# A change to a kernel

A Trainium2 kernel in Tile for eight cores. Each change is traced through the code before it is run; then its result is given, and at the end why.

## The inputs

From the reference program:

~~~python
D_MODEL = 1024
BATCH = 1
SEQ = 256
DEPTH = 2
N_A_LAYERS = DEPTH // 2
N_B_LAYERS = DEPTH - N_A_LAYERS
HEAD_DIM = 64
N_HEADS = D_MODEL // HEAD_DIM
DECAY_LORA = 64
AAA_LORA = 64
GATE_LORA = 160
N_SHIFT_MIX = 6
GN_EPS = 64e-5
RMS_EPS = 1e-6
SB_BLOCK = 128
N_GROUPS = 4
EXPERTS_PER_GROUP = 4
N_EXPERTS = N_GROUPS * EXPERTS_PER_GROUP
TOP_K_INNER = 2
D_EXPERT = 256
kernel_name = "yoco_rwkv7_stickbreak_hmoe"
_drawn_inputs = setup_float32
def setup_float32(seed: int = 0) -> dict:
    key = jax.random.key(0)
    ks = iter(jax.random.split(key, 48))
    C, H, N = D_MODEL, N_HEADS, HEAD_DIM
    nA, nB = N_A_LAYERS, N_B_LAYERS
    G, E, NE, F = N_GROUPS, EXPERTS_PER_GROUP, N_EXPERTS, D_EXPERT
    def nrm(shape, scale):
        return jax.random.normal(next(ks), shape, jnp.float32) * scale
    def unif(shape, lo, hi):
        return jax.random.uniform(next(ks), shape, jnp.float32, lo, hi)
    return {
        "x": nrm((BATCH, SEQ, C), 1.0),
        "norm_mix": 1.0 + nrm((DEPTH, C), 0.02),
        "norm_ffn": 1.0 + nrm((DEPTH, C), 0.02),
        "norm_kv": 1.0 + nrm((C,), 0.02),
        "norm_final": 1.0 + nrm((C,), 0.02),
        "rw_mix": unif((nA, N_SHIFT_MIX, C), 0.0, 1.0),
        "rw_w_rkv": nrm((nA, 3, C, C), C ** -0.5),
        "rw_w0": unif((nA, C), -5.0, -1.0),
        "rw_w1": nrm((nA, C, DECAY_LORA), C ** -0.5),
        "rw_w2": nrm((nA, DECAY_LORA, C), 0.1 * DECAY_LORA ** -0.5),
        "rw_a0": nrm((nA, C), 0.1),
        "rw_a1": nrm((nA, C, AAA_LORA), C ** -0.5),
        "rw_a2": nrm((nA, AAA_LORA, C), 0.1 * AAA_LORA ** -0.5),
        "rw_g1": nrm((nA, C, GATE_LORA), C ** -0.5),
        "rw_g2": nrm((nA, GATE_LORA, C), GATE_LORA ** -0.5),
        "rw_k_k": 0.85 + nrm((nA, C), 0.05),
        "rw_k_a": 1.0 + nrm((nA, C), 0.05),
        "rw_r_k": nrm((nA, H, N), 0.1),
        "rw_lnx_w": 1.0 + nrm((nA, C), 0.02),
        "rw_lnx_b": nrm((nA, C), 0.02),
        "rw_w_out": nrm((nA, C, C), C ** -0.5),
        "w_kv": nrm((C, 2 * C), C ** -0.5),
        "sb_w_q": nrm((nB, C, C), C ** -0.5),
        "sb_w_out": nrm((nB, C, C), C ** -0.5),
        "moe_w_group": nrm((DEPTH, C, G), C ** -0.5),
        "moe_b_group": nrm((DEPTH, G), 0.01),
        "moe_w_inner": nrm((DEPTH, C, G, E), C ** -0.5),
        "moe_b_inner": nrm((DEPTH, G, E), 0.01),
        "moe_w_gate": nrm((DEPTH, NE, C, F), C ** -0.5),
        "moe_w_up": nrm((DEPTH, NE, C, F), C ** -0.5),
        "moe_w_down": nrm((DEPTH, NE, F, C), F ** -0.5),
    }
def setup_float32(seed=0):
    import zlib
    import numpy as np
    out = dict(_drawn_inputs(seed))
    spreads = {}
    factors = {'norm_kv': 3.517,
     'norm_final': 8.281,
     'rw_w1': 6.683,
     'rw_w2': 6.596,
     'rw_lnx_w': 2.965,
     'rw_lnx_b': 2.845,
     'moe_b_group': 3.046,
     'moe_b_inner': 7.629}
    for name, (base, spread) in spreads.items():
        noise = np.random.default_rng([zlib.crc32(name.encode()), seed]).standard_normal(out[name].shape)
        drawn = base * np.exp(spread * noise) if base else spread * noise
        out[name] = __import__('jax').numpy.asarray(drawn.astype(out[name].dtype))
    for name, factor in factors.items():
        out[name] = (out[name] * factor).astype(out[name].dtype)
    return out
def setup_inputs():
    return {k: jnp.asarray(v).astype(jnp.bfloat16) for k, v in setup_float32(0).items()}
~~~

## The kernel

This version passes the check below. Parts that the changes do not touch are left out, as marked.

~~~python
import math
import numpy as np
import ml_dtypes
import concourse.bass as bass
from concourse import mybir
BF = mybir.dt.bfloat16
F32 = mybir.dt.float32
U8 = mybir.dt.uint8
HF = mybir.dt.float16
AF = mybir.ActivationFunctionType
OP = mybir.AluOpType
AX = mybir.AxisListType
ET = mybir.EngineType
G8 = [list(range(8))]
ALL = ("core_a", "core_b", "hbm")
GRP = ("core_a", "core_b")
TAB_E = "exp_and_others"
TAB_L = "natural_log_exp_and_others"
def input_shard_spec():
    return {
        "rw_w_rkv": (None, None, None, ALL),
        "rw_w0": (None, ALL),
        "rw_w2": (None, None, ALL),
        "rw_a0": (None, ALL),
        "rw_a2": (None, None, ALL),
        "rw_g2": (None, None, ALL),
        "rw_k_k": (None, ALL),
        "rw_k_a": (None, ALL),
        "rw_r_k": (None, ALL, None),
        "rw_lnx_w": (None, ALL),
        "rw_lnx_b": (None, ALL),
        "sb_w_q": (None, None, ALL),
        "moe_w_inner": (None, None, GRP, None),
        "moe_b_inner": (None, GRP, None),
        "moe_w_gate": (None, GRP, None, "hbm"),
# ... lines 36 to 38 left out
def kernel(tc, ins, outs):
    nc = tc.nc
    act, dve, pool, pe, sp = nc.scalar, nc.vector, nc.gpsimd, nc.tensor, nc.sync
    pid = nc.partition_id()
    C0 = 0.5 * math.exp(-0.5)
    with tc.sbuf_pool(name="sb", bufs=1) as sb, tc.psum_pool(name="ps", bufs=1) as psp, \
            tc.manual_schedule(engines={ET.Activation, ET.PE, ET.DVE, ET.SP}):
        rw = tc.alloc_tile_pool(name="rw", bufs=1)
        cur = [sb]
        def T(shape, name, dt=BF):
            return cur[0].tile(shape, dt, name=name)
        turn = [0]
        def PS(dt=F32, k=None):
            if k is None:
                k = turn[0] % 8
                turn[0] += 1
            return psp.tile([128, 512 if dt == F32 else 1024], dt, name="bank%d" % k, tag="bank%d" % k)
        act.preload_act_table_set(TAB_L)
        P = np.arange(128)[:, None]
# ... lines 58 to 60 left out
        LV = (1, 2, 4, 8, 16, 32, 64)
# ... lines 62 to 83 left out
        xt = rw.tile([128, 2, 1024], BF, name="xt")
# ... lines 85 to 92 left out
        sp.dma_start(out=ch[:], in_=d_ch[:])
        sp.dma_start(out=cf[:], in_=d_cf[:])
        w1 = rw.tile([128, 8, 64], BF, name="w1")
        a1 = rw.tile([128, 8, 64], BF, name="a1")
        g1 = rw.tile([128, 8, 160], BF, name="g1")
        wrkv = rw.tile([128, 3, 8, 128], BF, name="wrkv")
        def load_rkv(n):
            sp.dma_start(out=wrkv[:, n], in_=ins["rw_w_rkv"][0, n].rearrange("(p j) n -> p j n", j=8))
        load_rkv(1)
        sp.dma_start(out=w1[:], in_=ins["rw_w1"][0].rearrange("(p j) n -> p j n", j=8))
        sp.dma_start(out=a1[:], in_=ins["rw_a1"][0].rearrange("(p j) n -> p j n", j=8))
        load_rkv(0)
        wa2 = T([128, 128], "wa2")
        sp.dma_start(out=wa2[0:64, :], in_=ins["rw_w2"][0])
        sp.dma_start(out=wa2[64:128, :], in_=ins["rw_a2"][0])
        cv = T([128, 8], "cv")
        for i, n in enumerate(["rw_w0", "rw_a0", "rw_k_k", "rw_k_a"]):
            sp.dma_start(out=cv[:, i:i + 1], in_=ins[n].rearrange("o c -> c o"))
        cbt = T([128, off], "cbt")
        sp.dma_start(out=cbt[:], in_=d_cb[:])
        load_rkv(2)
        cut = T([128, 5 * 128], "cut", U8)
        sp.dma_start(out=cut[:], in_=d_cu[:])
        sp.dma_start(out=g1[:], in_=ins["rw_g1"][0].rearrange("(p j) n -> p j n", j=8))
        g2a = T([128, 128], "g2a")
        g2b = T([32, 128], "g2b")
        sp.dma_start(out=g2a[:], in_=ins["rw_g2"][0, 0:128, :])
        sp.dma_start(out=g2b[:], in_=ins["rw_g2"][0, 128:160, :])
        for i, n in enumerate(["rw_lnx_w", "rw_lnx_b"]):
            sp.dma_start(out=cv[:, 4 + i:5 + i], in_=ins[n].rearrange("o c -> c o"))
        sp.dma_start(out=cv[:, 6:7], in_=ins["rw_r_k"].rearrange("o h (c u) -> (o h c) u", u=1))
        xo = T([32, 1024], "xo")
        sp.dma_start(out=xo[:], in_=x[0, bass.ds(pid * 32, 32), :])
        gffn = T([128, 2, 8], "gffn")
        sp.dma_start(out=gffn[:], in_=ins["norm_ffn"].rearrange("l (p j) -> p l j", j=8))
        wo = [T([128, 8, 1024], "wo0"), T([128, 8, 1024], "wo1")]
        sp.dma_start(out=wo[0][:], in_=ins["rw_w_out"][0].rearrange("(r p) c -> p r c", p=128))
        wg_ = T([128, 2, 32], "wg_")
        wi_ = T([128, 2, 32], "wi_")
        sp.dma_start(out=wg_[:], in_=ins["moe_w_group"].rearrange("l (p j) g -> p l (j g)", j=8))
        sp.dma_start(out=wi_[:], in_=ins["moe_w_inner"].rearrange("l (p j) o e -> p l (j o e)", j=8))
        brow = T([1, 2, 8], "brow")
        sp.dma_start(out=brow[:, :, 0:4], in_=ins["moe_b_group"].rearrange("(o l) g -> o l g", o=1))
        sp.dma_start(out=brow[:, :, 4:8], in_=ins["moe_b_inner"].rearrange("l o e -> o l e"))
        gkv = T([128, 8], "gkv")
        gfin = T([128, 8], "gfin")
        wgate = T([128, 2, 4, 8, 128], "wgate")
        wup = T([128, 2, 4, 8, 128], "wup")
        wdn = T([128, 2, 4, 1024], "wdn")
# ... lines 142 to 144 left out
        def load_moe(l):
            for e in range(4):
                sp.dma_start(out=wgate[:, l, e], in_=ins["moe_w_gate"][l, e].rearrange("(p j) f -> p j f", j=8))
                sp.dma_start(out=wup[:, l, e], in_=ins["moe_w_up"][l, e].rearrange("(p j) f -> p j f", j=8))
            sp.dma_start(out=wdn[:, l], in_=ins["moe_w_down"][l].rearrange("e f c -> f e c"))
        load_moe(0)
        sp.dma_start(out=gkv[:], in_=ins["norm_kv"].rearrange("(p j) -> p j", j=8))
        sp.dma_start(out=gfin[:], in_=ins["norm_final"].rearrange("(p j) -> p j", j=8))
        sp.dma_start(out=wq[:], in_=ins["sb_w_q"][0].rearrange("(p j) n -> p j n", j=8))
        wkvr = ins["w_kv"].rearrange("(p j) n -> p j n", j=8)
        sp.dma_start(out=wk[:], in_=wkvr[:, :, bass.ds(pid * 128, 128)])
        sp.dma_start(out=wv[:], in_=wkvr[:, :, bass.ds(pid * 128 + 1024, 128)])
        def C(n):
            o, w = where[n]
            return cbt[:, o:o + w]
        ident, bdh, bd64, ones1k = C("ident"), C("bdh"), C("bd64"), C("ones1k")
        ntri, mbias = C("ntri"), C("mbias")
        identh, cmat = ch[:, 0:128], ch[:, 128:256]
        m3 = cut[:, 256:640].rearrange("p (a s) -> p a s", a=3)
        mab = cut[:, 0:256].rearrange("p (a s) -> p a s", a=2)
# ... lines 165 to 175 left out
        pool.memset(ones1[:], 1.0)
        def v2(ap):
            return ap.rearrange("p (t s) -> p t s", t=2)
        cur[0] = rw
# ... lines 180 to 183 left out
        mhalf = T([128, 4], "mhalf", F32)
# ... lines 185 to 189 left out
        S1 = T([128, 128], "S1")
# ... lines 191 to 196 left out
        for m in LV:
# ... lines 198 to 202 left out
            else:
                pool.memset(Zs[m][:], 0.0)
        def dummy(bank, n, k=512):
            for _ in range(n):
                pe.matmul(bank[:, 0:k], lhsT=warm[:, 0:128], rhs=warm[:, 0:k], start=True, stop=True)
# ... lines 208 to 216 left out
        mixf = T([128, 6, 8], "mixf", F32)
# ... lines 218 to 228 left out
        hn = T([128, 8, 256], "hn", HF)
        xx = T([128, 8, 256], "xx", HF)
        place = {0: (0, 0), 2: (0, 1), 4: (0, 2), 5: (0, 3), 1: (1, 0), 3: (1, 1), 6: (1, 2), 7: (2, 0)}
        def tbank(j):
            b, o = place[j]
            return bt[b][:, o * 256:(o + 1) * 256]
# ... lines 235 to 238 left out
        for j in range(8):
# ... lines 240 to 243 left out
            if j == 0:
                wa1 = T([128, 8, 2, 64], "wa1")
                dve.tensor_copy(mixf[:], mixv[:])
        dve.tensor_copy(wa1[:, :, 0, :], w1[:])
        dve.tensor_copy(wa1[:, :, 1, :], a1[:])
        wa1q = T([128, 8, 2, 64], "wa1q", HF)
        g1q = T([128, 8, 160], "g1q", HF)
        wrq = T([128, 3, 8, 128], "wrq", HF)
        def bmix(n, w):
            return mixv[:, n, :].unsqueeze(2).to_broadcast([128, 8, w])
        pool.tensor_tensor(wrq[:, 1], wrkv[:, 1], bmix(1, 128), OP.mult)
        pool.tensor_tensor(wa1q[:, :, 0, :], w1[:], bmix(3, 64), OP.mult)
        pool.tensor_tensor(wa1q[:, :, 1, :], a1[:], bmix(4, 64), OP.mult)
        pool.tensor_tensor(wrq[:, 2], wrkv[:, 2], bmix(2, 128), OP.mult)
        pool.tensor_tensor(g1q[:], g1[:], bmix(5, 160), OP.mult)
        dve.tensor_scalar(xx[:, :, 0], hn[:, :, 0], -1.0, None, OP.mult)
        for a, b in ((0, 2), (2, 4), (4, 6), (6, 8)):
            dve.tensor_tensor(xx[:, a:b, 1:256], hn[:, a:b, 0:255], hn[:, a:b, 1:256], OP.subtract)
        def mix_r(js):
            for j in js:
                act.activation(wrq[:, 0, j, :], wrkv[:, 0, j, :], AF.Copy, scale=mixf[:, 0, j:j + 1])
        mix_r(range(5))
# ... lines 266 to 271 left out
        kk_, lw_, lb_, rk_ = cvf[:, 2:3], cvf[:, 4:5], cvf[:, 5:6], cvf[:, 6:7]
        def mm_hn(out, w):
            return [lambda j=j: pe.matmul(out, lhsT=w[:, j], rhs=hn[:, j, :], start=(j == 0), stop=False, skip_group_check=True) for j in range(8)]
        def mm_xx(out, w):
            return [lambda j=j: pe.matmul(out, lhsT=w[:, j], rhs=xx[:, j, :], start=False, stop=(j == 7), skip_group_check=True) for j in range(8)]
        def run(l, n=None):
            for _ in range(len(l) if n is None else min(n, len(l))):
                l.pop(0)()
        def flat(ap):
            return ap.rearrange("p j m c -> p j (m c)")
        pk, pwa, pr = PS(k=4), PS(k=5), PS(k=6)
# ... lines 283 to 308 left out
        rn = T([128, 4], "rn", F32)
        E1 = T([128, 2, 132], "E1", F32)
        E2 = T([128, 2, 132], "E2", F32)
        cbias = T([128, 2, 2], "cbias", F32)
        kh = T([128, 256], "kh", F32)
        dve.tensor_scalar(rn[:], pn[:, 0:4], 1e-24, None, OP.max)
        pool.tensor_tensor(rn[:], rn[:], mhalf[:], OP.pow)
        dve.tensor_scalar(kh[:], pk[:, 0:256], cvf[:, 9:10], None, OP.mult)
        for t in range(2):
            dve.tensor_tensor_scan(cz[:, t, 1:129], onesb[:], thw[:, t * 128:(t + 1) * 128], 0.0, OP.add, OP.add)
            dve.tensor_tensor(cbias[:, t, :], cz[:, t, 64:65].to_broadcast([128, 2]), cf[:, 2:4], OP.mult)
            act.activation(E1[:, t, 0:129], cz[:, t, 0:129], AF.Exp, scale=-C0, bias=cbias[:, t, 0:1])
            act.activation(E2[:, t, 0:129], cz[:, t, 0:129], AF.Exp, scale=C0, bias=cbias[:, t, 1:2])
        act.preload_act_table_set(TAB_L)
        km = T([128, 256], "km", F32)
        dve.tensor_scalar(km[:], tha[:], cvf[:, 3:4], cvf[:, 10:11], OP.mult, OP.add)
        k2 = T([128, 256], "k2", F32)
        for t in range(2):
            for h in range(2):
                pe.matmul(pn[64 * h:64 * h + 64, 256 + t * 128:256 + (t + 1) * 128],
                          lhsT=rn[:, t * 2 + h:t * 2 + h + 1].to_broadcast([128, 64]), rhs=identf[:], start=True, stop=True)
        bb = T([128, 256], "bb", F32)
        AR = T([128, 2, 2, 128], "AR")
        BT = T([128, 2, 128], "BT")
        KT = T([128, 2, 128], "KT")
        dve.tensor_tensor(kh[:], kh[:], pn[:, 256:512], OP.mult)
        run(mr_)
        dve.scalar_tensor_tensor(bb[:], tha[:], 1.0, kh[:], OP.add, OP.mult)
        run(mm_hn(pv[:, 0:256], wrkv[:, 2]))
        mv_ = mm_xx(pv[:, 0:256], wrq[:, 2])
        pab = [[PS(k=1), PS(k=2)], [PS(k=7), PS(k=0)]]
        for t in range(2):
# ... lines 341 to 343 left out
            for h in range(2):
                hs = slice(64 * h, 64 * h + 64)
                pe.matmul(pab[t][h][:, 0:128], lhsT=BT[hs, t, :], rhs=AR[hs, t, 0, :], start=True, stop=True)
        run(mv_)
        for t in range(2):
            for h in range(2):
                dve.copy_predicated(MMab[:, t, h], mab[:, 0], pab[t][h][:, 0:128])
        dve.tensor_tensor(k2[:], pk[:, 0:256], km[:], OP.mult)
        for t in range(2):
            c = slice(t * 128, (t + 1) * 128)
            dve.tensor_tensor(AR[:, t, 1, :], pr[:, c], E1[:, t, 1:129], OP.mult)
            if t == 0:
                dve.tensor_tensor(KT[:, t, :], k2[:, c], E2[:, t, 1:129], OP.mult)
        vT = T([128, 256], "vT", HF)
        act.copy(vT[:], pv[:, 0:256])
        pMr = [[None, None], [None, None]]
        rkk = T([128, 256], "rkk")
        def chunk_mats(t, h):
            hs = slice(64 * h, 64 * h + 64)
            b = pMr[t][h] = PS(k=(7, 0, 3, 6)[2 * t + h])
            pe.matmul(b[:, 0:128], lhsT=BT[hs, t, :], rhs=AR[hs, t, 1, :], start=True, stop=True)
            pe.matmul(b[:, 128:384], lhsT=KT[hs, t, :], rhs=AR[hs, t].rearrange("p a s -> p (a s)"), start=True, stop=True)
        def chunk_evac(t, h):
            dve.copy_predicated(MMr[:, t, h], m3, pMr[t][h][:, 0:384].rearrange("p (a s) -> p a s", a=3))
        pW, pWt = [PS(k=5), PS(k=1)], [PS(k=4), PS(k=2)]
        def W_(t, h):
            return pW[t][:, h * 128:(h + 1) * 128]
        def Wt_(t, h):
            return pWt[t][:, h * 128:(h + 1) * 128]
        def ev(ap, m):
            return ap.rearrange("p h (q u c) -> p h q u c", u=2, c=m)[:, :, :, 0, :]
        def ev1(ap, m):
            return ap.rearrange("p (q u c) -> p q u c", u=2, c=m)[:, :, 0, :]
# ... lines 377 to 382 left out
        ABK = T([128, 3, 128], "ABK")
        AMV = T([128, 2, 2, 128], "AMV")
        pg, pmv, ptr = [None, None], [None], [None]
        lg = []
        sg1 = T([128, 256], "sg1", HF)
        sg2 = T([32, 256], "sg2", HF)
        eg = T([128, 2, 256], "eg", F32)
        h0 = sb.tile([128, 8, 32], F32, name="h0")
        WT = T([128, 2, 2, 128], "WT")
        def sig(i, step):
            np_ = (128, 32)[i]
            o = eg[0:np_, i, :]
            if step == 0:
                act.activation(o, pg[i][0:np_, 0:256], AF.Exp, scale=-1.0)
            elif step == 1:
                act.activation(o, o, AF.Ln, bias=1.0)
            else:
                act.activation((sg1, sg2)[i][:], o, AF.Exp, scale=-1.0)
        def gap(li, t):
            if (li, t) == (0, 0):
                for tt in range(2):
                    pe.matmul(pvm[:, tt * 128:(tt + 1) * 128], lhsT=vT[:, tt * 128:(tt + 1) * 128], rhs=cmat, start=True, stop=True)
                chunk_mats(0, 0)
            if (li, t) == (0, 1):
                act.copy(Vc[:], v2(pvm[:, 0:256]))
                dve.tensor_tensor(KT[:, 1, :], k2[:, 128:256], E2[:, 1, 1:129], OP.mult)
                chunk_mats(0, 1)
            if (li, t) == (1, 0):
                dve.tensor_copy(cvf[:, 4:7], cv[:, 4:7])
                dve.scalar_tensor_tensor(rkk[:], pr[:, 0:256], rk_, k2[:], OP.mult, OP.mult)
                chunk_mats(1, 0)
            if (li, t) == (1, 1):
                chunk_evac(0, 0)
                chunk_mats(1, 1)
            if (li, t) == (2, 0):
                pg[0] = PS(k=7)
                lg.extend(mm_hn(pg[0][:, 0:256], g1[:, :, 0:128]) + mm_xx(pg[0][:, 0:256], g1q[:, :, 0:128]))
                run(lg, 3)
            if (li, t) == (2, 1):
                chunk_evac(0, 1)
                ptr[0] = PS(BF, k=0)
                pe.transpose(ptr[0][:, 0:128], AR[:, 1, 0, :], ident)
                pe.transpose(ptr[0][:, 128:256], BT[:, 0, :], ident)
                pe.transpose(ptr[0][:, 256:384], KT[:, 0, :], ident)
                run(lg, 2)
            if (li, t) == (3, 0):
                act.copy(ABK[:], ptr[0][:, 0:384].rearrange("p (a s) -> p a s", a=3))
                pool.tensor_copy(AMV[:, 1, :, 0:64], ABK[:, 0, :].rearrange("p (h j) -> p h j", h=2))
                run(lg, 3)
            if (li, t) == (3, 1):
                chunk_evac(1, 0)
                run(lg, 3)
            if (li, t) == (4, 0):
                run(lg, 3)
            if (li, t) == (4, 1):
                chunk_evac(1, 1)
                run(lg)
                pg[1] = PS(k=3)
                lg.extend(mm_hn(pg[1][0:32, 0:256], g1[:, :, 128:160]) + mm_xx(pg[1][0:32, 0:256], g1q[:, :, 128:160]))
            if (li, t) == (5, 0):
                sig(0, 0)
                pmv[0] = PS(k=6)
                for q in range(4):
                    pe.matmul(pmv[0][:, q * 64:(q + 1) * 64], lhsT=MMr[:, q // 2, q % 2, 1, :], rhs=Vc[:, q // 2, (q % 2) * 64:(q % 2) * 64 + 64], start=True, stop=True)
                run(lg, 2)
            if (li, t) == (5, 1):
                sig(0, 1)
                dve.tensor_copy(AMV[:, :, :, 64:128], pmv[0][:, 0:256].rearrange("p (t h i) -> p t h i", t=2, h=2))
                run(lg, 4)
            if (li, t) == (6, 0):
                run(lg, 4)
        for li, m in enumerate(LV):
            nb = 64 // m
            Z = Zs[m]
            wt = MMab if m == 1 else WT
            for t in range(2):
                wv_ = ev(pW[t][:, 0:256].rearrange("p (h s) -> p h s", h=2), m)
# ... lines 460 to 468 left out
                act.copy(WT[:, t], pWt[t][:, 0:256].rearrange("p (h s) -> p h s", h=2))
                gap(li, t)
        px, px1 = PS(k=0), PS(k=7)
        XU = T([128, 2, 2, 128], "XU")
        for h in range(2):
            pe.matmul(px[:, h * 64:(h + 1) * 64], lhsT=WT[:, 0, h, :], rhs=AMV[:, 0, h, 64:128], start=True, stop=True)
        for h in range(2):
            pe.matmul(px1[:, h * 128:(h + 1) * 128], lhsT=WT[:, 1, h, :], rhs=AMV[:, 1, h, :], start=True, stop=True)
        dve.tensor_copy(XU[:, 0, :, 64:128], px[:, 0:128].rearrange("p (h i) -> p h i", h=2))
        dve.tensor_copy(XU[:, 1], px1[:, 0:256].rearrange("p (h i) -> p h i", h=2))
        sig(0, 2)
        run(lg)
        ps1 = PS(k=6)
        for h in range(2):
            hs = slice(64 * h, 64 * h + 64)
            pe.matmul(ps1[hs, 0:64], lhsT=ABK[:, 2, hs], rhs=Vc[:, 0, hs], start=True, stop=False)
            pe.matmul(ps1[hs, 0:64], lhsT=ABK[:, 1, hs], rhs=XU[:, 0, h, 64:128], start=False, stop=True)
        pyr = PS(k=1)
        for h in range(2):
            hs = slice(64 * h, 64 * h + 64)
            pe.matmul(pyr[hs, 0:128], lhsT=XU[:, 1, h, 0:64], rhs=MMr[:, 1, h, 0, :], start=True, stop=True)
        for i in range(3):
            sig(1, i)
        sc = T([128, 1], "sc", F32)
        dve.tensor_tensor(sc[:], E1[:, 0, 128:129], E2[:, 1, 0:1], OP.mult)
        YR = T([128, 128], "YR")
        dve.tensor_tensor(YR[:], pyr[:, 0:128], AR[:, 1, 1, :], OP.add)
        for h in range(2):
            hs = slice(64 * h, 64 * h + 64)
            dve.tensor_scalar(S1[hs, hs], ps1[hs, 0:64], sc[hs, :], None, OP.mult)
        py = [PS(k=5), PS(k=4)]
        for t in range(2):
            for h in range(2):
                hs = slice(64 * h, 64 * h + 64)
                o = py[t][hs, 0:128]
                pe.matmul(o, lhsT=Vc[:, t, hs], rhs=MMr[:, t, h, 2, :], start=True, stop=False, skip_group_check=True)
                pe.matmul(o, lhsT=XU[:, t, h, 64:128], rhs=MMr[:, t, h, 0, :], start=False, stop=(t == 0), skip_group_check=True)
        pgs, psb = PS(k=2), PS(k=0)
        pe.matmul(pgs[:, 0:256], lhsT=g2a[:], rhs=sg1[:], start=True, stop=False)
        pe.matmul(psb[:, 0:256], lhsT=bdh, rhs=rkk[:], start=True, stop=True)
        wbk = PS(k=1)
# ... lines 510 to 517 left out
        y1 = T([128, 2, 128], "y1", F32)
        y2 = T([128, 2, 128], "y2", F32)
        yg = sb.tile([128, 8, 32], HF, name="yg")
        act.activation(ysq[:, 0], py[0][:, 0:128], AF.Square)
        act.activation(ysq[:, 1], py[1][:, 0:128], AF.Square)
        dve.tensor_tensor(q1[:], psb[:, 0:256], vT[:], OP.mult)
        pe.matmul(pgs[:, 0:256], lhsT=g2b[:], rhs=sg2[:], start=False, stop=True)
        dummy(wbk, 2, 256)
        for t in range(2):
            pe.matmul(pvr[t][:, 0:128], lhsT=bd64, rhs=ysq[:, t], start=True, stop=True)
        dve.tensor_scalar(G1[:], pgs[:, 0:256], lw_, None, OP.mult)
        for t in range(2):
            dve.tensor_tensor(y1[:, t], py[t][:, 0:128], G1[:, t * 128:(t + 1) * 128], OP.mult)
# ... lines 531 to 544 left out
        cur[0] = mp = tc.alloc_tile_pool(name="mp", bufs=1, reuse_waits="tile")
        def exchange(parts, **kw):
            with tc.collective(replica_groups=G8, shared_outs=[o for o, _ in parts], sems=len(parts)) as cc:
                incs = [cc.remote_dma_broadcast_einops(o, i, remote_sem=s, **kw) for s, (o, i) in zip(cc.sems, parts)]
                for s, inc, (o, _) in zip(cc.sems, incs, parts):
                    cc.wait_inc(s, inc, acquire=[o])
        wr = T([128, 2, 8, 8], "wr")
        pool.tensor_copy(wr[:, :, :, 0:4], wg_[:].rearrange("p l (j g) -> p l j g", g=4))
        pool.tensor_copy(wr[:, :, :, 4:8], wi_[:].rearrange("p l (j g) -> p l j g", g=4))
        def out_proj(src, w, hprev, name):
            rcv = T([128, 8, 32], "rcv" + name, HF)
            exchange([(rcv[:], src[:])], rearrange="R p S f -> S p R f")
            h = T([128, 8, 32], "h" + name, F32)
            for i in range(2):
                po = PS()
                for j in range(4 * i, 4 * i + 4):
                    for r in range(8):
                        pe.matmul(po[:, (j % 4) * 32:(j % 4 + 1) * 32], lhsT=w[:, r, :].rearrange("p (q j) -> p j q", j=8)[:, j, :],
                                  rhs=rcv[:, r, :], start=(r == 0), stop=(r == 7))
                dve.tensor_tensor(h[:, 4 * i:4 * i + 4], hprev[:, 4 * i:4 * i + 4], po[:, 0:128].rearrange("p (j t) -> p j t", j=4), OP.add)
            dummy(PS(), 2)
            return h
        def rms(h, gains, name, dt=HF):
            sq = T([128, 8, 32], "sq" + name)
            for i in range(2):
                act.activation(sq[:, 4 * i:4 * i + 4], h[:, 4 * i:4 * i + 4], AF.Square)
            if gains is not None:
                hg = T([128, 8, 32], "hg" + name, F32)
                dve.tensor_tensor(hg[:], h[:], gains.unsqueeze(2).to_broadcast([128, 8, 32]), OP.mult)
            else:
                hg = h
            pm = PS()
            for j in range(8):
                pe.matmul(pm[:, 0:32], lhsT=ones1k, rhs=sq[:, j, :], start=(j == 0), stop=(j == 7))
            dummy(PS(), 7)
            rstd = T([128, 32], "rstd" + name, F32)
            act.activation(rstd[:], pm[:, 0:32], AF.Ln, bias=eps_rms)
            act.activation(rstd[:], rstd[:], AF.Exp, scale=-0.5)
            z = T([128, 8, 32], "z" + name, dt)
            for i in range(2):
                dve.tensor_tensor(z[:, 4 * i:4 * i + 4], hg[:, 4 * i:4 * i + 4], rstd[:].unsqueeze(1).to_broadcast([128, 4, 32]), OP.mult)
            return z
        def gather(z, name):
            za = [T([128, 8, 4, 32], "za%d%s" % (i, name), HF) for i in range(2)]
            exchange([(za[i][:].rearrange("p r j t -> p r (j t)"), z[:, 4 * i:4 * i + 4, :].rearrange("p j t -> p (j t)")) for i in range(2)],
                     repeat="R p f -> S p R f")
            return lambda j: za[j // 4][:, :, j % 4, :]
        def moe(l, za, h, name):
            act.preload_act_table_set(TAB_E)
            lg = T([128, 2, 12], "lg" + name, F32)
            pool.memset(lg[:], -1e30)
            gu = [PS()]
            def gateup(e, js):
                for i, w in enumerate([wgate, wup]):
                    for j in js:
                        pe.matmul(gu[e][:, i * 256:(i + 1) * 256], lhsT=w[:, l, e, j, :], rhs=za(j),
                                  start=(i + j == 0), stop=(j == 7), skip_group_check=True)
            if l == 0:
                dve.tensor_copy(wo[1][0:1, 0, 0:1], za(7)[0:1, 0, 0:1])
                sp.dma_start(out=wo[1][:], in_=ins["sb_w_out"][0].rearrange("(r p) c -> p r c", p=128))
                load_moe(1)
            plt = PS()
            gateup(0, range(4))
            pe.matmul(plt[0:8, 0:256], lhsT=brow[:, l, :], rhs=ones1[:], start=True, stop=False)
            for j in range(8):
                pe.matmul(plt[0:8, 0:256], lhsT=wr[:, l, j, :], rhs=za(j), start=False, stop=(j == 7))
# ... lines 611 to 650 left out
            def gateu(e):
                ug[e] = mp.tile([128, 256], BF, name="ug", tag="ug", bufs=2)
                dve.tensor_tensor(ug[e][:], gu[e][:, 256:512], gb[:, e, :], OP.mult)
            def tanh(e):
                b = gu[e]
                th[e] = mp.tile([128, 256], BF, name="th", tag="th", bufs=2)
                act.activation(th[e][:], b[:, 0:256], AF.Tanh, scale=0.5)
            def silu(e):
                s1[e] = mp.tile([128, 256], BF, name="s1", tag="s1", bufs=2)
                dve.scalar_tensor_tensor(s1[e][:], th[e][:], 1.0, gu[e][:, 0:256], OP.add, OP.mult)
            def gated(e):
                dve.tensor_tensor(hh[:, e, :], s1[e][:], ug[e][:], OP.mult)
            tanh(0)
            tanh(1)
            silu(0)
            silu(1)
            gu.append(PS())
            gateup(2, range(8))
            for e2 in range(2):
                pgb = PS()
                for ee_ in range(2):
                    e = e2 * 2 + ee_
                    for t in range(2):
                        pe.matmul(pgb[:, ee_ * 256 + t * 128:ee_ * 256 + (t + 1) * 128],
                                  lhsT=gate[:, t, e:e + 1].to_broadcast([128, 128]), rhs=ident, start=True, stop=True)
                act.copy(gb[:, 2 * e2:2 * e2 + 2, :], pgb[:].rearrange("p (a s) -> p a s", a=2))
            for e in range(2):
                gateu(e)
                gated(e)
            gu.append(PS())
            gateup(3, range(8))
            for e in (2, 3):
                tanh(e)
                gateu(e)
                silu(e)
                gated(e)
            act.preload_act_table_set(TAB_L)
            pout = [T([128, 8, 4, 32], "pout%d%s" % (i, name)) for i in range(2)]
            pd = [PS() for _ in range(4)]
            def down(j, es):
                for e in es:
                    pe.matmul(pd[j][:, 0:256], lhsT=wdn[:, l, e, :].rearrange("p (q j) -> p j q", j=8)[:, j, :],
                              rhs=hh[:, e, :], start=(e == 0), stop=(e == 3), skip_group_check=True)
            def evac(j):
                src = pd[j][:, 0:256].rearrange("p (s t) -> p s t", s=8)
                if j % 2 == 0:
                    dve.tensor_copy(pout[j // 4][:, :, j % 4, :], src)
                else:
                    act.copy(pout[j // 4][:, :, j % 4, :], src)
            for j in range(4):
                down(j, (0, 1, 2))
            for j in range(4):
                down(j, (3,))
                evac(j)
            pd += [PS() for _ in range(4)]
            for j in range(4, 8):
                down(j, (0, 1, 2, 3))
                evac(j)
            rc = [T([128, 8, 128], "rc%d%s" % (i, name)) for i in range(2)]
            exchange([(rc[i][:], pout[i][:].rearrange("p s j t -> p s (j t)")) for i in range(2)], rearrange="R p S f -> S p R f")
            hn_ = T([128, 8, 32], "hm" + name, F32)
            dummy(PS(), 7)
            for i in range(2):
                pr_ = PS()
                for r in range(8):
                    pe.matmul(pr_[:, 0:128], lhsT=ident, rhs=rc[i][:, r, :], start=(r == 0), stop=(r == 7))
                dve.tensor_tensor(hn_[:, 4 * i:4 * i + 4], h[:, 4 * i:4 * i + 4], pr_[:, 0:128].rearrange("p (j t) -> p j t", j=4), OP.add)
            return hn_
        h1 = out_proj(yg, wo[0], h0, "a0")
        z1 = rms(h1, gffn[:, 0, :], "r0")
        za1 = gather(z1, "g0")
        h2 = moe(0, za1, h1, "m0")
        wqs = T([128, 8, 128], "wqs", HF)
        wks = T([128, 8, 128], "wks", HF)
        wvs = T([128, 8, 128], "wvs", HF)
# ... lines 726 to 731 left out
        for js in (range(4), range(4, 8)):
# ... lines 733 to 741 left out
        def scores(b, h, last):
            hs = slice(64 * h, 64 * h + 64)
            pe.matmul(b[:, 0:256], lhsT=qk[hs, 1, 0:128], rhs=qk[hs, 0, :], start=False, stop=last, skip_group_check=True)
            pe.matmul(b[:, 256:384], lhsT=qk[hs, 1, 128:256], rhs=qk[hs, 0, 128:256], start=False, stop=last, skip_group_check=True)
# ... lines 746 to 766 left out
        V = T([128, 2, 128], "V", HF)
# ... lines 768 to 799 left out
        sp.dma_start(out=outs[0][0].rearrange("(r p) c -> p r c", p=32), in_=fa[:])
        mp.release()
~~~

## The check

Each version is built for the chip and then run in the instruction-level simulator with its race detector on. The run must end, and the outputs must be finite and agree with the reference within bounds. A version can fail by a data race, a semaphore race, a deadlock, NaN or inf, wrong values, a read of memory that it has not written, or a refusal by the build. The simulator fills memory that was never written with NaN and refuses most reads of bytes that still belong to an earlier tile. Tile gives a tile its slot at its first write; tiles of one tag take their slots in the order in which the code first writes them, while other ready work may be reordered; a deadlock over slots is found when the kernel is built. The race detector takes semaphore waits and drains, with what follows from them, as order. Queue order serves between TensorE's matmuls and transposes, except in the row-tile case below; on another engine it does not order a compute instruction's write after an earlier compute instruction's read, whatever the distance. It also counts as data races, when nothing orders them, two engines on one PSUM bank and 32-partition quadrant, reads included; two matmuls from different row tiles of one tiling mode into one bank and quadrant; and two Pool instructions in which different Q7 cores both read or both write the same 16 partitions, the cores being counted from each operand's start partition. A wait on an engine's compute instruction covers its earlier compute instructions. Most reads of SBUF or PSUM bytes last written under another tensor's name are refused, padding included.

## Change 1, to the kernel above

~~~diff
--- before.py
+++ after.py
@@ -29,6 +29,8 @@
         "rw_r_k": (None, ALL, None),
         "rw_lnx_w": (None, ALL),
         "rw_lnx_b": (None, ALL),
+        "rw_w_out": (None, ALL, None),
+        "sb_w_out": (None, ALL, None),
         "sb_w_q": (None, None, ALL),
         "moe_w_inner": (None, None, GRP, None),
         "moe_b_inner": (None, GRP, None),
@@ -105,12 +107,12 @@
         wa2 = T([128, 128], "wa2")
         sp.dma_start(out=wa2[0:64, :], in_=ins["rw_w2"][0])
         sp.dma_start(out=wa2[64:128, :], in_=ins["rw_a2"][0])
+        load_rkv(2)
         cv = T([128, 8], "cv")
         for i, n in enumerate(["rw_w0", "rw_a0", "rw_k_k", "rw_k_a"]):
             sp.dma_start(out=cv[:, i:i + 1], in_=ins[n].rearrange("o c -> c o"))
         cbt = T([128, off], "cbt")
         sp.dma_start(out=cbt[:], in_=d_cb[:])
-        load_rkv(2)
         cut = T([128, 5 * 128], "cut", U8)
         sp.dma_start(out=cut[:], in_=d_cu[:])
         sp.dma_start(out=g1[:], in_=ins["rw_g1"][0].rearrange("(p j) n -> p j n", j=8))
@@ -125,8 +127,8 @@
         sp.dma_start(out=xo[:], in_=x[0, bass.ds(pid * 32, 32), :])
         gffn = T([128, 2, 8], "gffn")
         sp.dma_start(out=gffn[:], in_=ins["norm_ffn"].rearrange("l (p j) -> p l j", j=8))
-        wo = [T([128, 8, 1024], "wo0"), T([128, 8, 1024], "wo1")]
-        sp.dma_start(out=wo[0][:], in_=ins["rw_w_out"][0].rearrange("(r p) c -> p r c", p=128))
+        wo = [T([128, 1024], "wo0"), T([128, 1024], "wo1")]
+        sp.dma_start(out=wo[0][:], in_=ins["rw_w_out"][0])
         wg_ = T([128, 2, 32], "wg_")
         wi_ = T([128, 2, 32], "wi_")
         sp.dma_start(out=wg_[:], in_=ins["moe_w_group"].rearrange("l (p j) g -> p l (j g)", j=8))
@@ -154,6 +156,7 @@
         wkvr = ins["w_kv"].rearrange("(p j) n -> p j n", j=8)
         sp.dma_start(out=wk[:], in_=wkvr[:, :, bass.ds(pid * 128, 128)])
         sp.dma_start(out=wv[:], in_=wkvr[:, :, bass.ds(pid * 128 + 1024, 128)])
+        sp.dma_start(out=wo[1][:], in_=ins["sb_w_out"][0])
         def C(n):
             o, w = where[n]
             return cbt[:, o:o + w]
@@ -247,7 +250,7 @@
         dve.tensor_copy(wa1[:, :, 0, :], w1[:])
         dve.tensor_copy(wa1[:, :, 1, :], a1[:])
         wa1q = T([128, 8, 2, 64], "wa1q", HF)
-        g1q = T([128, 8, 160], "g1q", HF)
+        xg = T([128, 8, 256], "xg", HF)
         wrq = T([128, 3, 8, 128], "wrq", HF)
         def bmix(n, w):
             return mixv[:, n, :].unsqueeze(2).to_broadcast([128, 8, w])
@@ -255,7 +258,6 @@
         pool.tensor_tensor(wa1q[:, :, 0, :], w1[:], bmix(3, 64), OP.mult)
         pool.tensor_tensor(wa1q[:, :, 1, :], a1[:], bmix(4, 64), OP.mult)
         pool.tensor_tensor(wrq[:, 2], wrkv[:, 2], bmix(2, 128), OP.mult)
-        pool.tensor_tensor(g1q[:], g1[:], bmix(5, 160), OP.mult)
         dve.tensor_scalar(xx[:, :, 0], hn[:, :, 0], -1.0, None, OP.mult)
         for a, b in ((0, 2), (2, 4), (4, 6), (6, 8)):
             dve.tensor_tensor(xx[:, a:b, 1:256], hn[:, a:b, 0:255], hn[:, a:b, 1:256], OP.subtract)
@@ -312,7 +314,7 @@
         cbias = T([128, 2, 2], "cbias", F32)
         kh = T([128, 256], "kh", F32)
         dve.tensor_scalar(rn[:], pn[:, 0:4], 1e-24, None, OP.max)
-        pool.tensor_tensor(rn[:], rn[:], mhalf[:], OP.pow)
+        pw = pool.tensor_tensor(rn[:], rn[:], mhalf[:], OP.pow)
         dve.tensor_scalar(kh[:], pk[:, 0:256], cvf[:, 9:10], None, OP.mult)
         for t in range(2):
             dve.tensor_tensor_scan(cz[:, t, 1:129], onesb[:], thw[:, t * 128:(t + 1) * 128], 0.0, OP.add, OP.add)
@@ -323,6 +325,13 @@
         km = T([128, 256], "km", F32)
         dve.tensor_scalar(km[:], tha[:], cvf[:, 3:4], cvf[:, 10:11], OP.mult, OP.add)
         k2 = T([128, 256], "k2", F32)
+        dve.tensor_tensor(k2[:], pk[:, 0:256], km[:], OP.mult)
+        KT = T([128, 2, 128], "KT")
+        for t in range(2):
+            pool.tensor_tensor(KT[:, t, :], v2(k2[:])[:, t], E2[:, t, 1:129], OP.mult)
+        with tc.issue_after(pw.ins):
+            for j in range(8):
+                pool.scalar_tensor_tensor(xg[:, j, :], xx[:, j, :], mixf[:, 5, j:j + 1], hn[:, j, :], OP.mult, OP.add)
         for t in range(2):
             for h in range(2):
                 pe.matmul(pn[64 * h:64 * h + 64, 256 + t * 128:256 + (t + 1) * 128],
@@ -330,7 +339,6 @@
         bb = T([128, 256], "bb", F32)
         AR = T([128, 2, 2, 128], "AR")
         BT = T([128, 2, 128], "BT")
-        KT = T([128, 2, 128], "KT")
         dve.tensor_tensor(kh[:], kh[:], pn[:, 256:512], OP.mult)
         run(mr_)
         dve.scalar_tensor_tensor(bb[:], tha[:], 1.0, kh[:], OP.add, OP.mult)
@@ -348,12 +356,7 @@
         for t in range(2):
             for h in range(2):
                 dve.copy_predicated(MMab[:, t, h], mab[:, 0], pab[t][h][:, 0:128])
-        dve.tensor_tensor(k2[:], pk[:, 0:256], km[:], OP.mult)
-        for t in range(2):
-            c = slice(t * 128, (t + 1) * 128)
-            dve.tensor_tensor(AR[:, t, 1, :], pr[:, c], E1[:, t, 1:129], OP.mult)
-            if t == 0:
-                dve.tensor_tensor(KT[:, t, :], k2[:, c], E2[:, t, 1:129], OP.mult)
+        dve.tensor_tensor(AR[:, 0, 1, :], pr[:, 0:128], E1[:, 0, 1:129], OP.mult)
         vT = T([128, 256], "vT", HF)
         act.copy(vT[:], pv[:, 0:256])
         pMr = [[None, None], [None, None]]
@@ -405,7 +408,7 @@
                 chunk_mats(0, 0)
             if (li, t) == (0, 1):
                 act.copy(Vc[:], v2(pvm[:, 0:256]))
-                dve.tensor_tensor(KT[:, 1, :], k2[:, 128:256], E2[:, 1, 1:129], OP.mult)
+                dve.tensor_tensor(AR[:, 1, 1, :], pr[:, 128:256], E1[:, 1, 1:129], OP.mult)
                 chunk_mats(0, 1)
             if (li, t) == (1, 0):
                 dve.tensor_copy(cvf[:, 4:7], cv[:, 4:7])
@@ -414,43 +417,47 @@
             if (li, t) == (1, 1):
                 chunk_evac(0, 0)
                 chunk_mats(1, 1)
+                pg[0] = PS(k=7)
+                lg.extend(mm_g(pg[0][:, 0:256], 0, 128))
+                run(lg, 1)
             if (li, t) == (2, 0):
-                pg[0] = PS(k=7)
-                lg.extend(mm_hn(pg[0][:, 0:256], g1[:, :, 0:128]) + mm_xx(pg[0][:, 0:256], g1q[:, :, 0:128]))
-                run(lg, 3)
+                run(lg, 2)
             if (li, t) == (2, 1):
                 chunk_evac(0, 1)
                 ptr[0] = PS(BF, k=0)
                 pe.transpose(ptr[0][:, 0:128], AR[:, 1, 0, :], ident)
                 pe.transpose(ptr[0][:, 128:256], BT[:, 0, :], ident)
                 pe.transpose(ptr[0][:, 256:384], KT[:, 0, :], ident)
-                run(lg, 2)
             if (li, t) == (3, 0):
                 act.copy(ABK[:], ptr[0][:, 0:384].rearrange("p (a s) -> p a s", a=3))
                 pool.tensor_copy(AMV[:, 1, :, 0:64], ABK[:, 0, :].rearrange("p (h j) -> p h j", h=2))
-                run(lg, 3)
+                run(lg, 2)
             if (li, t) == (3, 1):
                 chunk_evac(1, 0)
-                run(lg, 3)
+                run(lg)
             if (li, t) == (4, 0):
-                run(lg, 3)
+                sig(0, 0)
+                pg[1] = PS(k=3)
+                lg.extend(mm_g(pg[1][0:32, 0:256], 128, 160))
+                run(lg, 1)
             if (li, t) == (4, 1):
+                sig(0, 1)
                 chunk_evac(1, 1)
-                run(lg)
-                pg[1] = PS(k=3)
-                lg.extend(mm_hn(pg[1][0:32, 0:256], g1[:, :, 128:160]) + mm_xx(pg[1][0:32, 0:256], g1q[:, :, 128:160]))
+                run(lg, 2)
             if (li, t) == (5, 0):
-                sig(0, 0)
+                sig(0, 2)
                 pmv[0] = PS(k=6)
                 for q in range(4):
                     pe.matmul(pmv[0][:, q * 64:(q + 1) * 64], lhsT=MMr[:, q // 2, q % 2, 1, :], rhs=Vc[:, q // 2, (q % 2) * 64:(q % 2) * 64 + 64], start=True, stop=True)
+                run(lg, 1)
+            if (li, t) == (5, 1):
+                dve.tensor_copy(AMV[:, :, :, 64:128], pmv[0][:, 0:256].rearrange("p (t h i) -> p t h i", t=2, h=2))
                 run(lg, 2)
-            if (li, t) == (5, 1):
-                sig(0, 1)
-                dve.tensor_copy(AMV[:, :, :, 64:128], pmv[0][:, 0:256].rearrange("p (t h i) -> p t h i", t=2, h=2))
-                run(lg, 4)
             if (li, t) == (6, 0):
-                run(lg, 4)
+                run(lg)
+                sig(1, 0)
+        def mm_g(out, a, b):
+            return [lambda j=j: pe.matmul(out, lhsT=g1[:, j, a:b], rhs=xg[:, j, :], start=(j == 0), stop=(j == 7)) for j in range(8)]
         for li, m in enumerate(LV):
             nb = 64 // m
             Z = Zs[m]
@@ -472,30 +479,30 @@
         XU = T([128, 2, 2, 128], "XU")
         for h in range(2):
             pe.matmul(px[:, h * 64:(h + 1) * 64], lhsT=WT[:, 0, h, :], rhs=AMV[:, 0, h, 64:128], start=True, stop=True)
-        for h in range(2):
-            pe.matmul(px1[:, h * 128:(h + 1) * 128], lhsT=WT[:, 1, h, :], rhs=AMV[:, 1, h, :], start=True, stop=True)
         dve.tensor_copy(XU[:, 0, :, 64:128], px[:, 0:128].rearrange("p (h i) -> p h i", h=2))
-        dve.tensor_copy(XU[:, 1], px1[:, 0:256].rearrange("p (h i) -> p h i", h=2))
-        sig(0, 2)
-        run(lg)
         ps1 = PS(k=6)
         for h in range(2):
             hs = slice(64 * h, 64 * h + 64)
             pe.matmul(ps1[hs, 0:64], lhsT=ABK[:, 2, hs], rhs=Vc[:, 0, hs], start=True, stop=False)
+        for h in range(2):
+            pe.matmul(px1[:, h * 128:(h + 1) * 128], lhsT=WT[:, 1, h, :], rhs=AMV[:, 1, h, :], start=True, stop=True)
+        act.copy(XU[:, 1], px1[:, 0:256].rearrange("p (h i) -> p h i", h=2))
+        for h in range(2):
+            hs = slice(64 * h, 64 * h + 64)
             pe.matmul(ps1[hs, 0:64], lhsT=ABK[:, 1, hs], rhs=XU[:, 0, h, 64:128], start=False, stop=True)
+        sc = T([128, 1], "sc", F32)
+        dve.tensor_tensor(sc[:], E1[:, 0, 128:129], E2[:, 1, 0:1], OP.mult)
+        for h in range(2):
+            hs = slice(64 * h, 64 * h + 64)
+            dve.tensor_scalar(S1[hs, hs], ps1[hs, 0:64], sc[hs, :], None, OP.mult)
         pyr = PS(k=1)
         for h in range(2):
             hs = slice(64 * h, 64 * h + 64)
             pe.matmul(pyr[hs, 0:128], lhsT=XU[:, 1, h, 0:64], rhs=MMr[:, 1, h, 0, :], start=True, stop=True)
-        for i in range(3):
-            sig(1, i)
-        sc = T([128, 1], "sc", F32)
-        dve.tensor_tensor(sc[:], E1[:, 0, 128:129], E2[:, 1, 0:1], OP.mult)
+        sig(1, 1)
+        sig(1, 2)
         YR = T([128, 128], "YR")
         dve.tensor_tensor(YR[:], pyr[:, 0:128], AR[:, 1, 1, :], OP.add)
-        for h in range(2):
-            hs = slice(64 * h, 64 * h + 64)
-            dve.tensor_scalar(S1[hs, hs], ps1[hs, 0:64], sc[hs, :], None, OP.mult)
         py = [PS(k=5), PS(k=4)]
         for t in range(2):
             for h in range(2):
@@ -518,11 +525,10 @@
         y1 = T([128, 2, 128], "y1", F32)
         y2 = T([128, 2, 128], "y2", F32)
         yg = sb.tile([128, 8, 32], HF, name="yg")
+        pe.matmul(pgs[:, 0:256], lhsT=g2b[:], rhs=sg2[:], start=False, stop=True)
         act.activation(ysq[:, 0], py[0][:, 0:128], AF.Square)
         act.activation(ysq[:, 1], py[1][:, 0:128], AF.Square)
         dve.tensor_tensor(q1[:], psb[:, 0:256], vT[:], OP.mult)
-        pe.matmul(pgs[:, 0:256], lhsT=g2b[:], rhs=sg2[:], start=False, stop=True)
-        dummy(wbk, 2, 256)
         for t in range(2):
             pe.matmul(pvr[t][:, 0:128], lhsT=bd64, rhs=ysq[:, t], start=True, stop=True)
         dve.tensor_scalar(G1[:], pgs[:, 0:256], lw_, None, OP.mult)
@@ -551,19 +557,34 @@
         wr = T([128, 2, 8, 8], "wr")
         pool.tensor_copy(wr[:, :, :, 0:4], wg_[:].rearrange("p l (j g) -> p l j g", g=4))
         pool.tensor_copy(wr[:, :, :, 4:8], wi_[:].rearrange("p l (j g) -> p l j g", g=4))
+        def reduce_rows(partial, h, name, dt):
+            pout = [T([128, 8, 4, 32], "pout%d%s" % (i, name), dt) for i in range(2)]
+            pd = {}
+            def evac(j):
+                src = pd[j][:, 0:256].rearrange("p (s t) -> p s t", s=8)
+                if j % 2 == 0:
+                    dve.tensor_copy(pout[j // 4][:, :, j % 4, :], src)
+                else:
+                    act.copy(pout[j // 4][:, :, j % 4, :], src)
+            partial(pd, evac)
+            rc = [T([128, 8, 128], "rc%d%s" % (i, name), dt) for i in range(2)]
+            exchange([(rc[i][:], pout[i][:].rearrange("p s j t -> p s (j t)")) for i in range(2)], rearrange="R p S f -> S p R f")
+            hn_ = T([128, 8, 32], "hm" + name, F32)
+            dummy(PS(), 7)
+            for i in range(2):
+                pr_ = PS()
+                for r in range(8):
+                    pe.matmul(pr_[:, 0:128], lhsT=ident if dt == BF else identh, rhs=rc[i][:, r, :], start=(r == 0), stop=(r == 7))
+                dve.tensor_tensor(hn_[:, 4 * i:4 * i + 4], h[:, 4 * i:4 * i + 4], pr_[:, 0:128].rearrange("p (j t) -> p j t", j=4), OP.add)
+            return hn_
         def out_proj(src, w, hprev, name):
-            rcv = T([128, 8, 32], "rcv" + name, HF)
-            exchange([(rcv[:], src[:])], rearrange="R p S f -> S p R f")
-            h = T([128, 8, 32], "h" + name, F32)
-            for i in range(2):
-                po = PS()
-                for j in range(4 * i, 4 * i + 4):
-                    for r in range(8):
-                        pe.matmul(po[:, (j % 4) * 32:(j % 4 + 1) * 32], lhsT=w[:, r, :].rearrange("p (q j) -> p j q", j=8)[:, j, :],
-                                  rhs=rcv[:, r, :], start=(r == 0), stop=(r == 7))
-                dve.tensor_tensor(h[:, 4 * i:4 * i + 4], hprev[:, 4 * i:4 * i + 4], po[:, 0:128].rearrange("p (j t) -> p j t", j=4), OP.add)
-            dummy(PS(), 2)
-            return h
+            def partial(pd, evac):
+                for j in range(8):
+                    pd[j] = PS()
+                    pe.matmul(pd[j][:, 0:256], lhsT=w[:].rearrange("p (q j) -> p j q", j=8)[:, j, :],
+                              rhs=src[:].rearrange("p s t -> p (s t)"), start=True, stop=True)
+                    evac(j)
+            return reduce_rows(partial, hprev, name, HF)
         def rms(h, gains, name, dt=HF):
             sq = T([128, 8, 32], "sq" + name)
             for i in range(2):
@@ -594,14 +615,14 @@
             lg = T([128, 2, 12], "lg" + name, F32)
             pool.memset(lg[:], -1e30)
             gu = [PS()]
-            def gateup(e, js):
-                for i, w in enumerate([wgate, wup]):
+            def gateup(e, js, which=(0, 1)):
+                for i in which:
+                    w = (wgate, wup)[i]
                     for j in js:
                         pe.matmul(gu[e][:, i * 256:(i + 1) * 256], lhsT=w[:, l, e, j, :], rhs=za(j),
                                   start=(i + j == 0), stop=(j == 7), skip_group_check=True)
             if l == 0:
-                dve.tensor_copy(wo[1][0:1, 0, 0:1], za(7)[0:1, 0, 0:1])
-                sp.dma_start(out=wo[1][:], in_=ins["sb_w_out"][0].rearrange("(r p) c -> p r c", p=128))
+                dve.tensor_copy(wgate[0:1, 1, 0, 0, 0:1], za(7)[0:1, 0, 0:1])
                 load_moe(1)
             plt = PS()
             gateup(0, range(4))
@@ -665,7 +686,7 @@
             silu(0)
             silu(1)
             gu.append(PS())
-            gateup(2, range(8))
+            gateup(2, range(8), (0,))
             for e2 in range(2):
                 pgb = PS()
                 for ee_ in range(2):
@@ -674,6 +695,7 @@
                         pe.matmul(pgb[:, ee_ * 256 + t * 128:ee_ * 256 + (t + 1) * 128],
                                   lhsT=gate[:, t, e:e + 1].to_broadcast([128, 128]), rhs=ident, start=True, stop=True)
                 act.copy(gb[:, 2 * e2:2 * e2 + 2, :], pgb[:].rearrange("p (a s) -> p a s", a=2))
+            gateup(2, range(8), (1,))
             for e in range(2):
                 gateu(e)
                 gated(e)
@@ -685,37 +707,22 @@
                 silu(e)
                 gated(e)
             act.preload_act_table_set(TAB_L)
-            pout = [T([128, 8, 4, 32], "pout%d%s" % (i, name)) for i in range(2)]
-            pd = [PS() for _ in range(4)]
-            def down(j, es):
-                for e in es:
-                    pe.matmul(pd[j][:, 0:256], lhsT=wdn[:, l, e, :].rearrange("p (q j) -> p j q", j=8)[:, j, :],
-                              rhs=hh[:, e, :], start=(e == 0), stop=(e == 3), skip_group_check=True)
-            def evac(j):
-                src = pd[j][:, 0:256].rearrange("p (s t) -> p s t", s=8)
-                if j % 2 == 0:
-                    dve.tensor_copy(pout[j // 4][:, :, j % 4, :], src)
-                else:
-                    act.copy(pout[j // 4][:, :, j % 4, :], src)
-            for j in range(4):
-                down(j, (0, 1, 2))
-            for j in range(4):
-                down(j, (3,))
-                evac(j)
-            pd += [PS() for _ in range(4)]
-            for j in range(4, 8):
-                down(j, (0, 1, 2, 3))
-                evac(j)
-            rc = [T([128, 8, 128], "rc%d%s" % (i, name)) for i in range(2)]
-            exchange([(rc[i][:], pout[i][:].rearrange("p s j t -> p s (j t)")) for i in range(2)], rearrange="R p S f -> S p R f")
-            hn_ = T([128, 8, 32], "hm" + name, F32)
-            dummy(PS(), 7)
-            for i in range(2):
-                pr_ = PS()
-                for r in range(8):
-                    pe.matmul(pr_[:, 0:128], lhsT=ident, rhs=rc[i][:, r, :], start=(r == 0), stop=(r == 7))
-                dve.tensor_tensor(hn_[:, 4 * i:4 * i + 4], h[:, 4 * i:4 * i + 4], pr_[:, 0:128].rearrange("p (j t) -> p j t", j=4), OP.add)
-            return hn_
+            def partial(pd, evac):
+                def down(j, es):
+                    for e in es:
+                        pe.matmul(pd[j][:, 0:256], lhsT=wdn[:, l, e, :].rearrange("p (q j) -> p j q", j=8)[:, j, :],
+                                  rhs=hh[:, e, :], start=(e == 0), stop=(e == 3), skip_group_check=True)
+                for j in range(4):
+                    pd[j] = PS()
+                    down(j, (0, 1, 2))
+                for j in range(4):
+                    down(j, (3,))
+                    evac(j)
+                for j in range(4, 8):
+                    pd[j] = PS()
+                    down(j, (0, 1, 2, 3))
+                    evac(j)
+            return reduce_rows(partial, h, name, BF)
         h1 = out_proj(yg, wo[0], h0, "a0")
         z1 = rms(h1, gffn[:, 0, :], "r0")
         za1 = gather(z1, "g0")
~~~

### Trace

**Step 1. The diff, in order.**
- Shard spec: `rw_w_out` and `sb_w_out` sharded over rows.
- Loads: `load_rkv(2)` moves up. `wo` tiles become `[128, 1024]`, and `wo[1]` is loaded once near the start.
- `g1q` and its Pool multiply go. `xg` `[128,8,256]` HF comes, filled by eight Pool `scalar_tensor_tensor` under `tc.issue_after(pw.ins)`.
- `k2` moves up, and `KT` is produced on Pool for both t.
- `AR[:,1,1]` moves to gap (0,1).
- `gap`: `pg[0]` (bank 7) starts at (1,1), `pg[1]` (bank 3) at (4,0). `mm_g` has 8 matmuls, and the `sig` calls are earlier.
- Tail: `ps1` groups split around `px1`, `XU[:,1]` copied by ACT, S1 earlier, the `g2b` matmul earlier, one `dummy` gone.
- `reduce_rows` is shared by `out_proj` and `moe`. `out_proj` sends partial sums in HF.
- `moe`: the marker write goes to `wgate`, and `gateup(2)` is split in gate and up.

**Step 2. Row-sharded output weight.** `ins["rw_w_out"][0]` is now `[128,1024]`, core r holding rows 128r on. The old code multiplied `w[:, r, :]` by `rcv[:, r]`, which core r sent, so core r's `yg` pairs with exactly those rows. New: `lhsT=w[:].rearrange("p (q j) -> p j q", j=8)[:, j, :]` and `rhs` 256 wide, summed over r after the exchange. The two sums are the same contraction. Output partition q, channel 8q+j, is the layout of `h`.

**Step 3. `reduce_rows` shapes.** `pd[j][:,0:256]` viewed as (s 8, t 32) goes to `pout[j//4][:, :, j%4, :]`, shape [128,8,32]. The send view is `p s (j t)` with f=128, and `rc` is [128,8,128]. The sum over r uses `identh` for HF, so weights and data match. `h[:,4i:4i+4]` against `pr_` as (j 4, t 32) agrees. Names end in "a0" or "m0", giving "hma0" and "hmm0", with no clash. The attention call is left out; its `src` already had to fit `R p S f`, three dims, which `p s t -> p (s t)` also accepts.

**Step 4. Bank rotation.** Old `out_proj` took 2+1 = 3 turns. New takes 8+1+2 = 11, and 11 ≡ 3 mod 8, so later turns land on the same banks. In `moe` the count stays 8+1+2 in the same order. Could `out_proj` now wait on a bank that frees only later? j=0..7 takes all eight banks, each tile waiting for the last tile's reader. In layer a the printed readers feed `yg`, which these matmuls need anyway. Around the second call the lines are unseen, and no printed tile crosses it.

**Step 5. `xg` and the gate projection.** Old: g1·hn + (mix·g1)·xx. New: `xx*mixf[:,5,j] + hn`, then g1; the same value. `mixf` is written whole by `dve.tensor_copy(mixf[:], mixv[:])`; `xx` column 0 and columns 1:256 are written for all j; `hn` is read already. All operands are SBUF, starting at partition 0, so Pool may use them and each Q7 core keeps its own partitions. Old matmuls also mixed BF `g1` with HF `hn`.

**Step 6. Counts in `lg`.** First group: (1,1) 1, (2,0) 2, (3,0) 2, (3,1) the remaining 3: total 8, then `sig(0,0)` at (4,0). Second: (4,0) 1, (4,1) 2, (5,0) 1, (5,1) 2, (6,0) the remaining 2: total 8, then `sig(1,0)`. `start=(j==0)` and `stop=(j==7)` fit. `mm_g` is defined after `gap` but before the loop that calls it.

**Step 7. Banks in `gap`.** Bank 7: `pMr[0][0]` is read by `chunk_evac(0,0)` earlier in the same (1,1) branch, before `pg[0]`. Bank 3: `pMr[1][0]` is evacuated at (3,1), `pg[1]` comes at (4,0). Bank 6: `chunk_mats(1,1)` follows both late `pr` reads, `AR[:,1,1]` at (0,1) and `rkk` at (1,0). Bank 7 again for `px1`: `sig(0,0)` at (4,0) was the reader. Each hand-over is a new tile of one tag, which carries a wait.

**Step 8. `AR` and `KT` before their reads.** `chunk_mats(0,0)` and `(0,1)` read `AR[hs,0]` and `KT[hs,0]`; `AR[:,0,1]` is written ahead of the loop. `AR[:,1,1]` is written at (0,1), and its first printed read is `chunk_mats(1,0)` at (1,0). `KT` on Pool reads `k2` (DVE) and `E2` (ACT), both written above it; `k2` reads `pk`, already complete since `kh` reads it higher up.

**Step 9. Can Pool order close a cycle?** Pool is not in the manual set, so its ready work may be reordered. `xg` needs only `xx`, `hn`, `mixf` and an edge to `pw`. `KT` needs `k2`, which needs nothing from `xg`. The `AMV` copy needs `ABK`, so PE transposes that stand behind matmuls on `xg` 0..2; it cannot be ready before those. No cycle appears.

**Step 10. Split `ps1` groups.** h=0 opens partitions 0–63 with `start=True, stop=False`, then h=1 opens 64–127 in the same bank, then both are closed. Does the second `start` clear the first's bits? The Trainium skill's PSUM page says `first_mm` clears the bank over the quadrants written, and that groups in different quadrants of one bank are independent. h=0 owns quadrants 0–1, h=1 quadrants 2–3, so the sums stand. Both contract over 128 rows, so no row tiles differ. These calls lack `skip_group_check`; a group check coarser than quadrants could object, and nothing printed shows one.

**Step 11. Tail order.** PE: `px`, `ps1` first halves, `px1`, `ps1` second halves (need DVE's `XU[:,0]`), `pyr` (needs ACT's `XU[:,1]`). ACT: copy, `sig(1,1)`, `sig(1,2)`; then PE's `g2b` matmul waits for `sg2`, ahead of the `ysq` work. DVE's S1 needs `ps1` and `sc`. Every wait points backward. ACT reads bank 7 while DVE reads bank 0. The removed `dummy` wrote a bank whose result nobody read.

**Step 12. `moe`.** `dve.tensor_copy(wgate[0:1, 1, 0, 0, 0:1], ...)` is [1,1] to [1,1], in the layer-1 half. The DMA of `wgate[:,1,0]` then overwrites it and waits on the tile's write; layer 0 bytes are untouched. For `gateup(2,…,(1,))` start is False at j=0 because i+j=1: the gate half's start cleared that bank, so the up half overwrites, and `pgb` uses other banks. `gateu(2)` follows both.

**Step 13. Space.** Each `wo` drops from 16 KiB to 2 KiB per partition, 28 KiB saved. Added are 1.5 KiB (`xg` over `g1q`) and about 8 KiB per `out_proj`. There is room.

**Step 14. Weighing.** No certain fault was found. The riskiest new access is the interleaved `ps1` accumulation, closed by the disjoint `hs` halves. Next is `xg` on Pool, closed by complete writes of `xx`, `hn` and `mixf`. The remainder is a build objection or something in the unseen lines. The forecast is that the version will pass.

Verdict before the run: it passes the check (chance of passing: 80 in 100).

### Result

The version was refused by the build.

~~~text
ValueError: I-407: Engine Pool is invalid for TensorScalarPtr instruction. Must be DVE. A scalar_tensor_tensor runs only on the Vector engine (DVE), and the compiler refuses the program. Use nc.vector.scalar_tensor_tensor
~~~

## Trying a fix

No step of the trace found this: step 5 checked the values and the partitions of `xg`, not whether the engine has the instruction. I-407 says that Pool cannot run a TensorScalarPtr instruction, which is what `scalar_tensor_tensor` becomes, and that it must be on DVE. The line that sets it off is the added `pool.scalar_tensor_tensor(xg[:, j, :], ...)`, issued eight times with `mixf[:, 5, j:j + 1]` as its per-partition scalar. The other printed calls of that name are on `dve`. A repair that keeps `xg` on Pool must form xx*mix + hn with instructions Pool accepts. Moving the line to `dve` would also build, but would give up the change's use of Pool under `tc.issue_after(pw.ins)`. Pool already runs `tensor_tensor` with broadcast operands and in place (`rn`), so a multiply by the broadcast scalar and an in-place add replace it.

~~~diff
--- before.py
+++ after.py
@@ -332,5 +332,6 @@
         with tc.issue_after(pw.ins):
             for j in range(8):
-                pool.scalar_tensor_tensor(xg[:, j, :], xx[:, j, :], mixf[:, 5, j:j + 1], hn[:, j, :], OP.mult, OP.add)
+                pool.tensor_tensor(xg[:, j, :], xx[:, j, :], mixf[:, 5, j:j + 1].to_broadcast([128, 256]), OP.mult)
+                pool.tensor_tensor(xg[:, j, :], xg[:, j, :], hn[:, j, :], OP.add)
         for t in range(2):
             for h in range(2):
~~~

Both new instructions are plain `tensor_tensor` on SBUF, a form Pool already uses, so I-407 should go. Each Q7 core stays on its own partitions, and the add's dependence on the multiply is within one tile that Tile tracks. The product is rounded once more to fp16, small against bf16 inputs. No space is added. What remains is a fault the build stopped short of, chiefly the interleaved `ps1` groups or something in left-out lines. Chance of passing: 77 in 100.

The patched version passed the check.

The run confirms that the refusal is gone and that the extra rounding to fp16 stays within the bounds; the patched version was not run on a chip. The patch cures the fault for the check: the refused instruction is no longer issued, and `xg` is still formed on Pool under `tc.issue_after(pw.ins)`. It gives up the single fused instruction per j, sixteen Pool instructions standing for eight. No other printed line needs mending.

## Why change 1 failed

The rule that decides the case is stated by the build's message: it ties an instruction form to an engine, whatever the operands, their partitions or their order. Before the change nothing broke it: the gate mix was folded into the weights by one Pool `tensor_tensor` into `g1q`, a form that Pool has, and every printed `scalar_tensor_tensor` was issued on `dve`.

On a chip. The build refuses this version, so no program exists and nothing reaches a chip.

The trace in hindsight. Step 5 went wrong. It says "All operands are SBUF, starting at partition 0, so Pool may use them": memory and partitions were checked, and from that the legality of the instruction on Pool was inferred. Whether Pool has a `scalar_tensor_tensor` at all was never asked.

The printed code gave a warning. In the kernel before the change, the printed `scalar_tensor_tensor` calls, for `bb`, `rkk` and `silu`, are all on `dve`; the printed Pool calls are `memset`, `tensor_copy` and `tensor_tensor`. The change is therefore the first printed use of this form on Pool. That pattern is a hint, not proof.

Step 14 ranked `xg` on Pool as the second risk, yet "closed" it by complete writes of `xx`, `hn` and `mixf`, which does not bear on the engine. Steps 6 and 9, on the counts in `lg` and on the order of Pool's work, hold for the patched version too. The interleaved `ps1` groups, which step 10 feared a group check might refuse, passed unchanged.

To carry over. When a change issues an instruction form on an engine where the printed kernel never issues it, check that the engine has that instruction before checking its operands: `scalar_tensor_tensor` is for the Vector engine only, and on Pool the build refuses it.
